# A change to a kernel

A Trainium2 kernel in raw Bass. Each change is traced through the code before it is run; then its result is given, and at the end why.

## The inputs

From the reference program:

~~~python
D_MODEL = 1024
BATCH = 1
SEQ = 1024
DEPTH = 2
DEC_BATCH = 8
DEC_SEQ = 4
PAST_LEN = 8192
PAGE_SIZE = 128
MIX_W = D_MODEL
N_MIXERS = 4
BRANCH_W = MIX_W // N_MIXERS
S5_CH = 16
S5_GROUPS = BRANCH_W // S5_CH
S5_STATE = 64
HGRN_HEADS = 4
HGRN_DK = 64
HGRN_DV = BRANCH_W // HGRN_HEADS
MLSTM_HEADS = 4
MLSTM_DH = BRANCH_W // MLSTM_HEADS
RET_HEADS = 4
RET_DK = 32
RET_DV = BRANCH_W // RET_HEADS
ROPE_BASE = 10000.0
CHUNK = 64
EPS = 1e-6
LOGI_PAD = -1e30
PROJ_SIZES = (
    BRANCH_W, BRANCH_W,
    HGRN_HEADS * HGRN_DK, HGRN_HEADS * HGRN_DK, BRANCH_W, BRANCH_W,
    BRANCH_W, BRANCH_W, BRANCH_W, BRANCH_W, MLSTM_HEADS, MLSTM_HEADS, BRANCH_W,
    RET_HEADS * RET_DK, RET_HEADS * RET_DK, BRANCH_W, BRANCH_W,
)
D_IN = sum(PROJ_SIZES)
kernel_name = 'hymba_style_s5_hgrn2_mlstm_retnet_step'
~~~

The reference program's inputs, by name, type and shape:

~~~text
x_prompt: float32 [1, 1024, 1024]
x_sample: float32 [8, 4, 1024]
state_s5_re: float32 [2, 8, 16, 64]
state_s5_im: float32 [2, 8, 16, 64]
state_hgrn: float32 [2, 8, 4, 64, 64]
state_mlstm_C: float32 [2, 8, 4, 64, 64]
state_mlstm_n: float32 [2, 8, 4, 64]
state_mlstm_m: float32 [2, 8, 4]
state_ret: float32 [2, 8, 4, 32, 64]
norm_w: float32 [2, 1024]
w_in: float32 [2, 1024, 3592]
w_out: float32 [2, 1024, 1024]
final_norm_w: float32 [1024]
s5_lambda_re: float32 [2, 16, 64]
s5_lambda_im: float32 [2, 16, 64]
s5_B_re: float32 [2, 16, 64, 16]
s5_B_im: float32 [2, 16, 64, 16]
s5_C_re: float32 [2, 16, 16, 64]
s5_C_im: float32 [2, 16, 16, 64]
s5_D: float32 [2, 256]
s5_log_dt: float32 [2, 16]
s5_w_glu: float32 [2, 256, 256]
hgrn_lb_logits: float32 [2, 256]
mlstm_b_i: float32 [2, 4]
mlstm_b_f: float32 [2, 4]
~~~

## The kernel

This version passes the check below. Parts that the changes do not touch are left out, as marked.

~~~python
from contextlib import ExitStack
import numpy as np
import concourse.bass as bass
from concourse import mybir
F32 = mybir.dt.float32
F32R = mybir.dt.float32r
U8 = mybir.dt.uint8
ALU = mybir.AluOpType
ACT = mybir.ActivationFunctionType
AX = mybir.AxisListType.X
P = 128
D = 1024
KT = D // P
SEQ, DEPTH, NB, DSEQ = 1024, 2, 8, 4
PAST = 8192
HALF = SEQ // 2
TS = NB * DSEQ
W = HALF + TS
WP = HALF + P
CH = 128
NCH = HALF // CH
# ... lines 22 to 39 left out
    def inc(self, key):
        assert key in self.value and key not in self.fired, (self.name, key)
        self.fired.add(key)
        return self.sem, self.unit
# ... lines 44 to 48 left out
    def inc(self):
        self.n += 1
        return self.sem, 1
# ... lines 52 to 57 left out
        self.free = Signal(nc, ctx, name + "_free", uses)
# ... lines 59 to 105 left out
    def project(n, br, after=None):
# ... lines 107 to 261 left out
NL = len(LEVELS)
SLEV = [2, 1]
DLEV = [16, 8, 4, 2, 1]
DB = 32
# ... lines 266 to 313 left out
def trunk_kernel(nc, inp, out, parts=("hg", "ml", "rt", "s5")):
    plan = make_plan(parts)
    ctx = ExitStack()
    with ctx:
# ... lines 318 to 371 left out
        for s, part in plan:
# ... lines 373 to 395 left out
            elif s in mixes and part == "C":
                sample = s[2] == NCH
# ... lines 398 to 404 left out
        psum = ctx.enter_context(nc.psum_tensor("psum", [P, 8, 512], F32))
        PB = [Bank(nc, ctx, f"proj{i}", [k for k in proj_uses if bank_of[k] == i], psum[:, i, :]) for i in range(3)]
        scores = Bank(nc, ctx, "scores", score_keys, psum[:, 3:5, :])
# ... lines 408 to 412 left out
        def C(name):
            at, rows, width = CONST[name]
            return const[0:rows, at:at + width]
        ident = C("ident")
# ... lines 417 to 437 left out
        ST = sb("ST", [P, 4, CH])
# ... lines 439 to 441 left out
        ex = sb("ex", [P, 512])
# ... lines 443 to 447 left out
        QE = sb("QE", [P, NL, 2, CH])
# ... lines 449 to 473 left out
        E = R1.take(10, 2 * CH)
# ... lines 475 to 477 left out
        rq, rk = R1.take(4, W), R1.take(W)
# ... lines 479 to 483 left out
        mq, mk = R2.take(4, W), R2.take(2, W)
# ... lines 485 to 521 left out
        def q_rows(s):
            if s[0] == "hg":
                return E[:, 2:6].rearrange("p l x -> p (l x)")
            if s[1] == 1:
                return hq2.rearrange("p a x -> p (a x)")[:, 0:1024]
            return (mixT[:, 2:4, :] if s[0] == "ml" else xt).rearrange("p a x -> p (a x)")[:, 0:1024]
# ... lines 528 to 624 left out
        act_done = Chain(nc, ctx, "act_done")
        dve_done = Chain(nc, ctx, "dve_done")
# ... lines 627 to 642 left out
        ex_add = signal("ex_add", ml_mixes)
# ... lines 644 to 702 left out
        def before(keys, key, back=1):
# ... lines 704 to 741 left out
        def _(sp):
# ... lines 743 to 770 left out
            def norm_weights(n):
                src = inp["final_norm_w"] if n == "final" else inp["norm_w"][n // 2]
                sp.dma_start(normw[:, :], src.rearrange("(o d) -> o d", o=1).broadcast_to([P, D])).then_inc(*nw_in.inc(n))
# ... lines 774 to 794 left out
            for s, part in plan:
# ... lines 796 to 809 left out
                elif s[0] == "s5set" and part == "s":
                    l = s[1]
                    sp.wait_ge(*set_dve.at(s + ("E",)))
# ... lines 813 to 823 left out
                elif s[0] == "s5" and part == "u":
# ... lines 825 to 837 left out
                    sp.dma_start(sE.rearrange("p r q b -> p (r q b)"), Em[l]).then_inc(*s5_in["E"].inc(s))
# ... lines 839 to 1043 left out
        def _(act):
            act.wait_ge(*pool_setup.at("all"))
            blocks = list(in_blocks)
            def split_high():
# ... lines 1048 to 1052 left out
                for h in range(2):
                    c = weight_half(b, h)
                    nc.scalar.activation(wlo[:, hslot[b], c], wraw[:, wslot[b], c], ACT.Copy, scale=-1.0).then_inc(*wneg_done.inc(b + (h,)))
                c = slice(0, KT * BLOCK[b[1]][2])
                nc.scalar.activation(whi[:, hslot[b], c], wraw[:, wslot[b], c], ACT.Copy).then_inc(*whi_done.inc(b))
            loads = list(w_loads[2:])
            def load_until(i):
                while loads and len(w_loads) - len(loads) <= i:
# ... lines 1061 to 1064 left out
                    else:
# ... lines 1066 to 1068 left out
                        sample = prev + (NCH,)
                        if sample in pieces:
                            act.wait_ge(*PB[bank_of[sample]].full.at(sample))
# ... lines 1072 to 1096 left out
            nc.scalar.activation(param_rows[0:16, 2, :].rearrange("p (a x) -> p a x", a=2), dt_pairs.rearrange("p (a o) -> p a o", o=1).broadcast_to([16, 2, 64]),
                                 ACT.Copy).then_inc(*dt_rows.inc("wide"))
            act.wait_ge(*aux.full.at(("params", -1)))
            nc.scalar.activation(lb[:, 0:4], aux.t[:, 48:52], ACT.Copy).then_inc(*params.inc("lb"))
            nc.scalar.activation(s5v[:, 0:3, :], aux.t[:, 0:48].rearrange("p (k x) -> p k x", k=3), ACT.Copy).then_inc(*params.inc("s5"))
            nc.scalar.activation(s5d[:, :, :], aux.t[:, 52:56].rearrange("p (l j) -> p l j", l=DEPTH), ACT.Copy).then_inc(*params.inc("D"))
            act.wait_ge(*params.at("D"))
            nc.scalar.activation(param_rows[0:1, 0, 0:1], param_rows[0:1, 0, 0:1], ACT.Copy).then_inc(*aux.free.inc(("params", -1)))
# ... lines 1105 to 1108 left out
            def take_piece(k):
# ... lines 1110 to 1122 left out
                if kind == "av":
# ... lines 1124 to 1126 left out
                    if name == "ml_ifg":
                        act.wait_ge(*ml_clear.at(n))
                        nc.scalar.activation(ifc[0:ln, at, :], columns(k, 0, 8)[0][0], ACT.Copy).then_inc(*act_done.inc())
                    moves = gate_moves(k, ps, at, ln)
                    for src, dst, _ in moves:
                        nc.scalar.activation(dst, src, ACT.Copy).then_inc(*act_done.inc())
# ... lines 1133 to 1140 left out
                if name == "hg_f":
                    dsts = by_chunk(hf, k[2], at, ln)
                    for i, (dst, of) in enumerate(dsts):
                        nc.scalar.activation(dst, of(ps), ACT.Copy).then_inc(*(done if i == len(dsts) - 1 else act_done.inc()))
                elif name == "ml_q":
                    act.wait_ge(*ml_clear.at(n))
                    for par in range(2):
                        r = slice(par * 64, par * 64 + 64)
                        nc.scalar.activation(mq[r, 2 * k[2] + par, at:at + ln], ps[r, :], ACT.Copy).then_inc(
                            *(done if par else act_done.inc()))
                elif name == "ml_k":
                    nc.scalar.activation(mk[:, k[2], at:at + ln], ps, ACT.Copy, scale=0.125).then_inc(*done)
                elif name == "ml_v":
                    if tiled(k):
                        for h, (src, _) in enumerate(columns(k, 0, 256)):
                            nc.scalar.activation(mvv[0:ln, at, h, 0:64], src, ACT.Copy).then_inc(*(done if h == 3 else act_done.inc()))
                        return
                    nc.scalar.activation(mvv[0:ln, at, :, 0:64], ps.rearrange("p (h v) -> p h v", h=4), ACT.Copy).then_inc(*done)
# ... lines 1159 to 1161 left out
                elif name == "s5_x":
                    hi = min(at + ln, HALF)
                    parts_ = [(at, hi, 8, 0)] + [(HALF, W, DSEQ, HALF)] * (at + ln > HALF)
                    for a, e, tau, base in parts_:
                        size = HALF if base == 0 else TS
                        dst = ux[:, k[2], base:base + size].rearrange("p (t b) -> p t b", t=tau)[:, :, (a - base) // tau:(e - base) // tau]
                        nc.scalar.activation(dst, ps[:, a - at:e - at].rearrange("p (b t) -> p t b", t=tau), ACT.Copy).then_inc(
                            *(done if a == parts_[-1][0] else act_done.inc()))
                elif name in ("hg_i", "rt_v"):
                    for src, c in columns(k, 0, 256):
                        nc.scalar.activation((hv if name == "hg_i" else rv)[0:ln, at, c], src, ACT.Copy).then_inc(*(done if c.stop == 256 else act_done.inc()))
            for s, part in plan:
# ... lines 1174 to 1177 left out
                if s[0] == "norm":
                    n, t = s[1], part
                    r = chunk_len(t)
                    for g in range(2):
                        u = ("norm", n, t, g)
                        act.wait_ge(*PB[bank_of[u]].full.at(u))
                        nc.scalar.activation(hhi[:, 4 * g:4 * g + 4, t * P:t * P + r],
                                             PB[bank_of[u]].t.rearrange("p (k c) -> p k c", k=4)[:, :, 0:r],
                                             ACT.Copy).then_inc(*hhi_done.inc((n, t, g)))
# ... lines 1187 to 1198 left out
                elif s[0] == "s5set" and part == "p2":
# ... lines 1200 to 1205 left out
                    nc.scalar.activation(cs, ph, ACT.Sin, scale=-0.5, bias=C("halfpi")).then_inc(*vec_act.inc("sin"))
                elif s[0] == "s5set" and part == "e":
                    l = s[1]
                    act.wait_ge(*aux.full.at(s + ("C",)))
                    for ri in range(2):
                        for a in range(2):
                            src = aux.t[64 * a:64 * a + 64, (2 * ri + a) * P:(2 * ri + a + 1) * P].rearrange("p (q c) -> p q c", q=8)
                            nc.scalar.activation(cCT[64 * a:64 * a + 64, ri], src, ACT.Copy).then_inc(
                                *(aux.free.inc(s + ("C",)) if ri == a == 1 else act_done.inc()))
                elif s[0] == "s5set" and part in SET_PIECES:
                    i = int(part[1])
                    for a in range(1 + (part[0] == "k")):
# ... lines 1218 to 1220 left out
                        if part[0] == "t":
                            nc.scalar.activation(cWT[:, i % 2 * 4:i % 2 * 4 + 4, i // 2, :], bank.t.rearrange("p (q x) -> p q x", q=4), ACT.Copy).then_inc(*bank.free.inc(u))
                        else:
                            nc.scalar.activation(cK[:, 8 * a + 4 * i:8 * a + 4 * i + 4, :], bank.t[0:16, :].rearrange("p (q x) -> p q x", q=4), ACT.Copy).then_inc(*bank.free.inc(u))
                elif s in s5_x0.value and part == "w":
                    act.wait_ge(*upd.full.at(s + ("w",)))
                    for a in range(2):
                        r = slice(64 * a, 64 * a + 64)
                        nc.scalar.activation(sX0[r].rearrange("p r q b -> p r b q"), upd.t[r, P:3 * P].rearrange("p (r b a q) -> p r b a q", r=2, b=NB, a=2)[:, :, :, a, :],
                                             ACT.Copy).then_inc(*(s5_x0.inc(s) if a else act_done.inc()))
                elif s[0] == "s5" and part == "y":
# ... lines 1232 to 1238 left out
                    for i in range(2):
                        nc.scalar.activation(Yall.rearrange("p (t q c) -> p q t c", t=8, q=8)[:, 4 * i:4 * i + 4],
                                             scores.t[:, i, :].rearrange("p (q t c) -> p q t c", q=4, t=8), ACT.Copy).then_inc(
                            *(scores.free.inc(k) if i else act_done.inc()))
                    if odd:
                        for a in range(2):
                            r = slice(64 * a, 64 * a + NB)
                            nc.scalar.activation(Ys[r].rearrange("p (t q c) -> p q t c", t=DSEQ, q=8), upd.t[r, :].rearrange("p (q t c) -> p q t c", q=8, t=DSEQ),
                                                 ACT.Copy).then_inc(*(upd.free.inc(s + ("y",)) if a else act_done.inc()))
                        nc.scalar.activation(state_rows[0:64, 1], aux.t[0:64, 2 * P:4 * P].rearrange("p (r x) -> p r x", r=2), ACT.Copy).then_inc(*s5_rows.inc(s))
                        nc.scalar.activation(state_rows[0:8, 2], aux.t[0:8, 0:2 * P].rearrange("p (r x) -> p r x", r=2), ACT.Copy).then_inc(*aux.free.inc(s + ("y",)))
# ... lines 1250 to 1313 left out
                elif s in mixes and part == "AX":
# ... lines 1315 to 1317 left out
                    for v in ([E[:, 0:8]] if c < NCH else [E[:, 0:2, 0:2 * T], E[:, 7:8, 0:2 * T]]):
# ... lines 1319 to 1321 left out
                    nc.scalar.activation(E[:, 8, 0:2 * T], chunk(hcum, c), ACT.Exp).then_inc(*hg_exp.inc(s))
                    if c == 0:
                        Wn = HALF + TS * (n % 2)
                        act.wait_ge(*gated.at(last_piece[(n, "hg_q")]))
                        past = [m for m in hg_mixes if m[1] < n]
                        if past:
                            act.wait_ge(*hg_prod.at(past[-1]))
                        if ("rt", n - 1, NCH) in samples:
                            act.wait_ge(*ss_new.at(("rt", n - 1, NCH)))
                        for par in range(2):
                            r = slice(par * 64, par * 64 + 64)
                            nc.scalar.activation(hq2[r, par, 0:2 * Wn], hq[r, 0:2 * Wn], ACT.Copy).then_inc(*(hg_pad.inc(n) if par else act_done.inc()))
                elif s in hg_evac.value and part == "P":
# ... lines 1335 to 1344 stand in the diff
                    for g in range(4):
                        r = slice(DB * g, DB * g + DB)
                        nc.scalar.activation(ST[r, :, r], D32[r, :, :], ACT.Copy).then_inc(*(hg_st.inc(s) if g == 3 else act_done.inc()))
                elif s in mixes and part == "B0":
                    br, n, c = s
                    T = chunk_len(c)
                    turn, tk = aux.t, s + ("turn",)
                    if br == "hg" and 0 < c < NCH:
                        act.wait_ge(*upd.full.at((br, n, c - 1, "U")))
                    elif before(mixes, s):
                        act.wait_ge(*y_done.at(before(mixes, s, 2 if br != "hg" and c else 1)))
                    act.wait_ge(*aux.full.at(tk))
                    keys, gains = keys_of(br, c), columns_of(br, c)
                    if br == "ml":
                        nb = 1 if c < NCH else NB
                        g, sp_, em, wk, cs = (gains[:, 4 * i:4 * i + 4] for i in range(5))
                        cs = gains[:, 16:16 + 2 * nb]
                        nc.scalar.activation(gains[0:T, 0:4], turn[0:T, 256:260], ACT.Copy).then_inc(*act_done.inc())
                        nc.scalar.activation(gains[0:T, 4:8], turn[0:T, 260:264], ACT.Exp).then_inc(*act_done.inc())
                        nc.scalar.activation(gains[0:T, 8:12], turn[0:T, 264:268], ACT.Exp, scale=-1.0).then_inc(*act_done.inc())
                        nc.scalar.activation(gains[0:T, 12:16], turn[0:T, 268:272], ACT.Exp).then_inc(*act_done.inc())
                        nc.scalar.activation(cs, turn[:, 272:272 + 2 * nb], ACT.Exp).then_inc(*act_done.inc())
                        act.wait_ge(*act_done.now())
                        for h in range(4):
                            nc.scalar.activation(keys[0:T, h * 64:h * 64 + 64], turn[0:T, h * 64:h * 64 + 64], ACT.Copy,
                                                 scale=gains[0:T, 12 + h:13 + h]).then_inc(*(aux.free.inc(tk) if h == 3 else act_done.inc()))
                        act.wait_ge(*ex_add.at(s))
                        for h in range(4):
                            v = ex[0:T, h * T:h * T + T]
                            nc.scalar.activation(v, v, ACT.Exp, bias=gains[0:T, h:h + 1]).then_inc(*(ex_exp.inc(s) if h == 3 else act_done.inc()))
                    elif br == "hg":
                        nc.scalar.activation(gains[0:T, 0:4], turn[0:T, 256:260], ACT.Copy).then_inc(*act_done.inc())
                        nc.scalar.activation(keys[0:T, :], turn[0:T, 0:256], ACT.Copy).then_inc(*aux.free.inc(tk))
                    else:
                        nc.scalar.activation(keys[0:T, 0:128], turn[0:T, 0:128], ACT.Copy).then_inc(*aux.free.inc(tk))
                elif s in mixes and part == "D":
# ... lines 1381 to 1387 left out
                    nc.scalar.activation(mixT[:, mix_rows(br, n)[0]:mix_rows(br, n)[1] + 1, cols(c)],
                                         aux.t[:, 0:256].rearrange("p (j t) -> p j t", j=2)[:, :, 0:T], ACT.Copy).then_inc(*aux.free.inc(mk_))
# ... lines 1390 to 1395 left out
        def _(dve):
# ... lines 1397 to 1431 left out
            def take_piece(k):
# ... lines 1433 to 1460 left out
                if q:
                    for h in range(4):
                        r = slice(32 * h, 32 * h + 32)
                        nc.vector.tensor_tensor(rq[r, h, at:at + ln], a[r, :], b[r, :], ALU.add).then_inc(*dve_done.inc())
                else:
                    nc.vector.tensor_tensor(rk[:, at:at + ln], a, b, ALU.add).then_inc(*dve_done.inc())
# ... lines 1467 to 1488 left out
            for s, part in plan:
# ... lines 1490 to 1504 left out
                elif s[0] == "proj" and part[0] == "mm":
                    n = s[1]
                    if part[1] == pieces_of_block(n, "ml_ifg")[0]:
# ... lines 1508 to 1511 left out
                        nc.vector.memset(mq, 0.0).then_inc(*dve_done.inc())
                        nc.vector.memset(mvv[:, :, :, 64:65], 1.0).then_inc(*ml_clear.inc(n))
                    if part[1] == (n, "rt_qk", 0, 0):
# ... lines 1515 to 1518 left out
                        nc.vector.memset(rq, 0.0).then_inc(*dve_done.inc())
# ... lines 1520 to 1522 left out
                elif s[0] == "s5set" and part in ("p", "p2", "p3", "e", "e2", "e3", "b", "va", "vb", "wa", "wb"):
# ... lines 1524 to 1645 left out
                    if part in ("e", "e2", "e3"):
# ... lines 1647 to 1666 left out
                        nc.vector.memset(small[0:1, 57:58], 0.0).then_inc(*set_dve.inc(s + ("E",)))
                    elif part == "b":
# ... lines 1669 to 1672 left out
                        dve.wait_ge(*aux.free.at(s + ("C",)))
# ... lines 1674 to 1694 left out
                elif s[0] == "s5" and part in ("w", "w2", "w3"):
# ... lines 1696 to 1706 left out
                    if part == "w":
                        dve.wait_ge(*s5_in["E"].at(s))
# ... lines 1709 to 1800 left out
                elif s[0] == "hgpre":
# ... lines 1802 to 1812 left out
                    for lo, hi, at in ((0, HALF, 0), (HALF, 2 * HALF, 0), (2 * HALF, 2 * W, HALF))[:2 + n % 2]:
                        nc.vector.tensor_tensor_scan(hcum[:, lo:hi], C("reset")[:, at:at + hi - lo], hcum[:, lo:hi], 0.0, ALU.mult, ALU.add).then_inc(*dve_done.inc())
# ... lines 1815 to 1820 left out
                elif s[0] == "mlpre" and part is None:
# ... lines 1822 to 1835 left out
                    nc.vector.tensor_tensor_scan(cum, C("reset")[0:4, 0:Wn], lf, 0.0, ALU.mult, ALU.add).then_inc(*dve_done.inc())
                    settle()
                    first = slice(HALF, W, DSEQ)
# ... lines 1839 to 1855 left out
                    for lo, hi, w, prev in ((0, HALF, CH, mp), (HALF, W, DSEQ, m0))[:1 + n % 2]:
                        k = (hi - lo) // w
                        nc.vector.tensor_tensor(per_chunk(SP_, lo, hi, w), per_chunk(A_, lo, hi, w),
                                                prev[:, :].rearrange("p (c o) -> p c o", o=1).broadcast_to([4, k, w]), ALU.add).then_inc(*dve_done.inc())
                        nc.vector.tensor_tensor(per_chunk(WK_, lo, hi, w), per_chunk(G_, lo, hi, w),
                                                per_chunk(A_, lo, hi, w)[:, :, w - 1:w].broadcast_to([4, k, w]), ALU.add).then_inc(*dve_done.inc())
                    settle()
                    nc.vector.memset(small[0:4, 62:63], 0.0).then_inc(*pre_dve.inc(s + (0,)))
                elif s in mixes and part == "A0":
                    n, c = s[1:]
                    T, cc = chunk_len(c), cols(c)
# ... lines 1867 to 1870 left out
                    for i, w in [*enumerate(levels(c)), (7, None)]:
                        blk, at = (2 * w, w) if w else ((CH if c < NCH else DSEQ),) * 2
                        x, e = (v.rearrange("p (m w) -> p m w", w=blk) for v in (chunk(hcum, c), E[:, i, 0:2 * T]))
                        nc.vector.tensor_tensor(e, x, x[:, :, at - 1:at].broadcast_to([P, 2 * T // blk, blk]), ALU.subtract).then_inc(
                            *(dve_done.inc() if w else hg_diff.inc(s)))
                    nc.vector.tensor_tensor(E[:, 9, 0:2 * T], chunk(hq, c), chunk(hk, c), ALU.mult).then_inc(*dve_done.inc())
                elif s in mixes and part == "A1":
                    n, c = s[1:]
                    T, cc = chunk_len(c), cols(c)
# ... lines 1880 to 1883 left out
                    nc.vector.tensor_copy(hdec[:, c % 2, :, 0:nb], E[:, 8, 0:2 * T].rearrange("p (j t) -> p j t", j=2)[:, :, L - 1:T:L]).then_inc(*dve_done.inc())
                    for i, w in enumerate(levels(c)):
                        ks = [halves(v, w)[:, :, 0] for v in (E[:, i, 0:2 * T], chunk(hk, c))]
                        nc.vector.tensor_tensor(ks[0], ks[0], ks[1], ALU.mult).then_inc(*dve_done.inc())
                    nc.vector.tensor_tensor(E[:, 7, 0:2 * T], E[:, 7, 0:2 * T], chunk(hk, c), ALU.mult).then_inc(*dve_done.inc())
# ... lines 1889 to 1892 left out
                    for i, w in enumerate(levels(c)):
                        e2 = E[:, i, 0:2 * T].rearrange("p (o m g w) -> p o m g w", o=1, g=2, w=w)[:, :, :, 1].broadcast_to([P, 2, T // w, w])
                        nc.vector.tensor_tensor(QE[:, i, :, 0:T].rearrange("p a (m w) -> p a m w", w=w), e2,
# ... lines 1896 to 1900 left out
                    nc.vector.tensor_tensor(decayed_q(c), E[:, 8, 0:2 * T].rearrange("p (o x) -> p o x", o=1).broadcast_to([P, 2, 2 * T]),
                                            q2, ALU.mult).then_inc(*hg_qd.inc(s))
                elif s in hg_mixes and part == "P":
# ... lines 1904 to 1908 left out
                        dve.wait_ge(*hg_st.at(past[-1]))
                    if c == NCH:
                        dve.wait_ge(*outb.full.at(before(mixes, s)))
                    dve.wait_ge(*scores.full.at(s + (0,)))
                    ls = DLEV if c < NCH else SLEV
                    for i, w in enumerate(ls):
                        if i:
                            settle()
                        if i == len(ls) - 1 and c < NCH:
                            dve.wait_ge(*hg_evac.at(s))
# ... lines 1919 to 1925 stand in the diff
                    settle()
                    m = len(DLEV) * 16
                    nc.vector.copy_predicated(dt[0:T, :, 0:DB], cm[0:T, m:m + DB].rearrange("p (o t) -> p o t", o=1).broadcast_to([T, 4, DB]),
                                              small[0:T, 0:4].rearrange("p (h o) -> p h o", o=1).broadcast_to([T, 4, DB])).then_inc(*hg_pred.inc(s))
                elif s in mixes and part == "B0" and s[0] != "hg":
                    br, n, c = s
                    T = chunk_len(c)
                    prev = before(mixes, s)
                    stt = ST if c < NCH else STs
                    if prev:
# ... lines 1936 to 1953 stand in the diff
                elif s in mixes and part in ("I", "S"):
                    br, n, c = s
                    dv = 65 if br == "ml" else 64
                    v_all = {"hg": hv, "rt": rv}.get(br)
                    def expand(h):
                        vs = (v_all[0:TS, c, h * 64:h * 64 + 64] if v_all is not None else mvv[0:TS, c, h, 0:64])
                        nc.vector.tensor_tensor(vexp[h % 2].rearrange("p (b v) -> p b v", b=NB),
                                                vs.rearrange("p (o v) -> p o v", o=1).broadcast_to([TS, NB, 64]),
                                                C("bmask").rearrange("p (b o) -> p b o", o=1).broadcast_to([TS, NB, 64]), ALU.mult).then_inc(*vexp_done.inc(s + (h,)))
                    if part == "I":
# ... lines 1964 to 1974 left out
                        if s[:2] != ("rt", 1):
                            nc.vector.memset(q_rows(s), 0.0).then_inc(*dve_done.inc())
                        settle()
                        for a in range(2):
                            place = q_rows(s).rearrange("p (j a x) -> p a j x", j=2, a=2)[:, a]
                            src = (decayed_q(NCH)[:, a].rearrange("p (j t) -> p j t", j=2) if br == "hg" else
                                   (rq if br == "rt" else mq).rearrange("p (j a) t -> p a j t", a=2)[:, a, :, HALF:W])
# ... lines 1982 to 1992 left out
                    for j in range(2 if br != "rt" else 0):
                        dec = (hdec[:, c % 2, j, :] if br == "hg" else columns_of(br, c)[:, 16 + NB * j:16 + NB * j + NB])
                        sv = sst[:, j, :, 0:dv]
                        nc.vector.tensor_tensor(sv, sv, dec.rearrange("p (b o) -> p b o", o=1).broadcast_to([P, NB, dv]), ALU.mult).then_inc(*dve_done.inc())
# ... lines 1997 to 2002 left out
                    if br == "rt":
                        nc.vector.tensor_scalar(sst[:, 0, :, 0:64], sst[:, 0, :, 0:64], C("gam")[:, 1:2], None, ALU.mult).then_inc(*dve_done.inc())
# ... lines 2005 to 2008 left out
                    if s[:2] == ("rt", 1):
                        nc.vector.memset(q_rows(s), 0.0).then_inc(*dve_done.inc())
                    settle()
                    nc.vector.memset(small[0:1, 59:60], 0.0).then_inc(*ss_new.inc(s))
                elif s in mixes and part == "N":
                    br, n, c = s
                    T, cc = chunk_len(c), cols(c)
                    nb = 1 if c < NCH else NB
                    prev = before(mixes, s)
                    stt = ST if c < NCH else STs
                    dv = 65 if br == "ml" else 64
                    gains = columns_of(br, c)
                    v_all = {"hg": hv, "rt": rv}.get(br)
                    dve.wait_ge(*outb.full.at(s))
                    if prev:
                        dve.wait_ge(*aux.full.at(prev + ("mixed",)))
                    yf = y[0:T, :, :]
# ... lines 2026 to 2035 stand in the diff
                        den = small[0:T, 32:36]
                        nc.vector.scalar_tensor_tensor(den, ex[0:T, 64:260:65], -1.0, ex[0:T, 64:260:65], ALU.mult, ALU.max).then_inc(*dve_done.inc())
                        nc.vector.scalar_tensor_tensor(yf.rearrange("p h v -> p (h v)").rearrange("p (h v) -> p h v", h=4), mo[0:T, c, :].rearrange("p (h v) -> p h v", h=4), 1.0, num[:, :, 0:64], ALU.add, ALU.mult).then_inc(*dve_done.inc())
                        settle()
                        nc.vector.tensor_tensor(den, den, gains[0:T, 8:12], ALU.max).then_inc(*dve_done.inc())
                        settle()
                        nc.vector.reciprocal(den, den).then_inc(*dve_done.inc())
                        settle()
                        nc.vector.tensor_tensor(yf, yf, den.rearrange("p (h o) -> p h o", o=1).broadcast_to([T, 4, 64]), ALU.mult).then_inc(*dve_done.inc())
# ... lines 2045 to 2058 left out
                    if nb == 1:
                        dve.wait_ge(*upd.full.at(s + ("U",)))
                        if br == "rt":
                            nc.vector.tensor_tensor(S_rt[:, :], S_rt[:, :], upd.t[:, 0:64], ALU.add).then_inc(*dve_done.inc())
                            settle()
                            nc.vector.tensor_scalar(S_rt[:, :], S_rt[:, :], C("gam")[:, 0:1], None, ALU.mult).then_inc(*upd.free.inc(s + ("U",)))
                        else:
                            S = S_hg if br == "hg" else S_ml
                            for j in range(2):
                                dec = hdec[:, c % 2, j, 0:1] if br == "hg" else gains[:, 16 + j:17 + j]
                                nc.vector.scalar_tensor_tensor(S[:, j, :], S[:, j, :], dec, upd.t[:, j * dv:(j + 1) * dv], ALU.mult, ALU.add).then_inc(
# ... lines 2070 to 2075 left out
                    nc.vector.tensor_tensor(yf, yf, rs[0:T, :].rearrange("p (h o) -> p h o", o=1).broadcast_to([T, 4, 64]), ALU.mult).then_inc(*y_done.inc(s))
# ... lines 2077 to 2106 left out
        def _(pe):
            pe.wait_ge(*const_in.at("packed"))
            pe.wait_ge(*dt_rows.at("wide"))
            for k, (rows_, at_) in enumerate(((16, 0), (16, 16), (16, 32), (4, 48), (4, 52))):
                mm = nc.tensor.transpose(aux.t[:, at_:at_ + rows_], param_rows[0:rows_, k, :], ident[0:rows_, 0:rows_])
            mm.then_inc(*aux.full.inc(("params", -1)))
            pe.wait_ge(*pool_setup.at("all"))
            for s, part in plan:
                if s[0] == "norm":
                    for t in [part]:
                        r = chunk_len(t)
                        pe.wait_ge(*h_done.at((s[1], t)))
                        for g in range(2):
# ... lines 2120 to 2122 left out
                            for k in range(4):
                                mm = nc.tensor.transpose(bank.t[:, k * P:k * P + r], tile_rows((s[1], t))[0:r, g, k * P:(k + 1) * P],
                                                         ident[0:r, 0:r])
# ... lines 2126 to 2173 left out
                elif s[0] == "s5set" and part in SET_PIECES:
# ... lines 2175 to 2183 left out
                    else:
                        for q in range(4):
                            for ri in range(2):
                                for a, bank in enumerate(banks):
                                    h = slice(64 * a, 64 * a + 64)
# ... lines 2189 to 2192 left out
                elif s[0] == "s5" and part == "w":
# ... lines 2194 to 2204 left out
                    if odd:
# ... lines 2206 to 2212 left out
                        for ri in range(2):
                            mm = nc.tensor.transpose(upd.t[:, P + P * ri:2 * P + P * ri], state_rows[:, 0, ri, :], ident)
                        mm.then_inc(*upd.full.inc(s + ("w",)))
                elif s[0] == "s5" and part == "y":
# ... lines 2217 to 2220 left out
                    def both_halves(out, T_cols, b0, X):
                        for q in range(8):
                            for a in range(2):
                                nc.tensor.matmul(out(q, a), U[:, 8 * a + q, b0], sT[:, 8 * a + q, T_cols], start=True, stop=False)
                            for ri in range(2):
                                for a in range(2):
                                    h = slice(64 * a, 64 * a + 64)
                                    v = slice(0, T_cols.stop - T_cols.start)
                                    yield nc.tensor.matmul(out(q, a), X(h, ri, q), V_rows(s[1], h, ri, q)[:, v], start=False, stop=ri == 1)
                    scores.claim(pe, s + (1,))
                    *_, mm = both_halves(lambda q, a: scores.t[64 * a:64 * a + 64, q // 4, q % 4 * P:(q % 4 + 1) * P], slice(0, P), slice(0, 64), lambda h, ri, q: sX[h, ri, q, 0:64])
                    mm.then_inc(*scores.full.inc(s + (1,)))
                    if odd:
                        upd.claim(pe, s + ("y",))
                        *_, mm = both_halves(lambda q, a: upd.t[64 * a:64 * a + NB, q * 64:(q + 1) * 64], slice(64, P), slice(64, 72), lambda h, ri, q: sX0[h, ri, q, :])
                        mm.then_inc(*upd.full.inc(s + ("y",)))
                        aux.claim(pe, s + ("y",))
                        for ri in range(2):
                            nc.tensor.transpose(aux.t[0:8, P * ri:P + P * ri], s5x[:, ri, :], ident)
                            mm = nc.tensor.transpose(aux.t[0:64, 2 * P + P * ri:3 * P + P * ri], sXf[:, ri].rearrange("p b q -> p (b q)"), ident)
                        mm.then_inc(*aux.full.inc(s + ("y",)))
                elif s[0] == "s5" and part == "s":
                    odd = s[1] % 2
                    def turned(out, rows_, nb, steps_):
                        for a in range(2):
                            for t in range(steps_):
                                yield nc.tensor.transpose(out(a, t), rows_[64 * a:64 * a + nb, t * P:(t + 1) * P], ident[64 * a:64 * a + nb, 64 * a:64 * a + nb])
# ... lines 2248 to 2273 left out
                elif s[0] == "mlpre" and part is None:
# ... lines 2275 to 2278 left out
                    for t in range(NCH):
                        for i in range(2):
                            mm = nc.tensor.transpose(scores.t[0:4, i, t * P:(t + 1) * P], ifc[:, t, 4 * i:4 * i + 4], ident)
                    mm.then_inc(*scores.full.inc(s + (0,)))
                    if n % 2:
                        upd.claim(pe, s + ("s",))
                        for i in range(2):
                            mm = nc.tensor.transpose(upd.t[0:4, TS * i:TS * i + TS], ifc[0:TS, NCH, 4 * i:4 * i + 4], ident[0:TS, 0:TS])
                        mm.then_inc(*upd.full.inc(s + ("s",)))
                elif s in mixes and part in ("B0", "I", "C", "S"):
                    br, n, c = s
                    T, cc = chunk_len(c), cols(c)
                    sample = c == NCH
                    stt = ST if c < NCH else STs
                    dv = 65 if br == "ml" else 64
# ... lines 2294 to 2298 left out
                    def q(h):
                        if br == "hg":
                            return decayed_q(c)[:, h % 2, h // 2 * T:h // 2 * T + T]
                        return (rq if br == "rt" else mq)[:, h, cc]
                    def state(h, b=None):
                        j = 0 if br == "rt" else h // 2
                        if b is not None:
                            return sst[:, j, b, 0:dv]
                        return S_rt[:, :] if br == "rt" else (S_hg if br == "hg" else S_ml)[:, j, :]
                    def score_bank(j):
                        scores.claim(pe, s + (j,))
                        if br == "hg":
                            pe.wait_ge(*hg_prod.at(s))
# ... lines 2312 to 2334 stand in the diff
                    if part == "B0":
                        if br == "hg":
                            pe.wait_ge(*hg_prod.at(s))
                        elif br == "rt":
                            pe.wait_ge(*rot_done.at(n))
                        else:
                            pe.wait_ge(*pre_dve.at(("mlpre", n, 0)))
                        if c in (0, NCH):
                            for k in [k for k in pieces if k[0] == n and k[1] in ("hg_i", "rt_v", "ml_v", "ml_k", "ml_q") and k[1][:2] == br]:
                                pe.wait_ge(*PB[bank_of[k]].free.at(k))
                        aux.claim(pe, tk)
                        if br == "rt":
                            mm = nc.tensor.transpose(aux.t[0:T, 0:P], rk[:, cc], ident)
                        else:
                            for j in range(2):
                                src = E[:, 7, j * T:j * T + T] if br == "hg" else mk[:, j, cc]
                                mm = nc.tensor.transpose(aux.t[0:T, j * P:(j + 1) * P], src, ident)
                        if br == "hg":
                            for j in range(2):
                                mm = nc.tensor.matmul(aux.t[0:T, 256 + 2 * j:258 + 2 * j], E[:, 9, j * T:j * T + T], C("headsel"), start=True, stop=True)
                        if br == "ml":
                            for i, slot in enumerate((G_, SP_, M_, WK_)):
                                nc.tensor.transpose(aux.t[0:T, 256 + 4 * i:260 + 4 * i], rows[:, slot, cc], ident[0:4, 0:4])
                            nb = NB if sample else 1
                            for j in range(2):
                                lhs = C("selj")[:, j * P:(j + 1) * P]
                                last = rows[:, SP_, HALF + DSEQ - 1:W:DSEQ] if sample else rows[:, SP_, cc.stop - 1:cc.stop]
# ... lines 2362 to 2379 left out
                    if sample:
# ... lines 2381 to 2390 left out
                    for h in range(4):
                        o = outb.t[0:T, h * dv:(h + 1) * dv]
                        if br != "ml":
                            if sample:
                                for b in range(NB):
                                    nc.tensor.matmul(o, q_rows(s)[:, h * 256 + TS * b:h * 256 + TS * (b + 1)], state(h, b), start=b == 0, stop=False)
                            else:
                                nc.tensor.matmul(o, q(h), state(h), start=True, stop=False)
                        mm = nc.tensor.matmul(o, stt[0:T, h, 0:T], v(h), start=br == "ml", stop=True)
                    mm.then_inc(*outb.full.inc(s))
                    if br == "ml":
# ... lines 2402 to 2413 stand in the diff
                    if not sample:
                        uk = s + ("U",)
                        upd.claim(pe, uk)
                        for h in range(4):
                            p0 = 32 * h if br == "rt" else h % 2 * 64
                            c0 = 0 if br == "rt" else h // 2 * dv
                            mm = nc.tensor.matmul(upd.t[p0:p0 + dk, c0:c0 + dv], keys[0:T, h * dk:(h + 1) * dk], v(h), start=True, stop=True)
                        mm.then_inc(*upd.full.inc(uk))
                    else:
                        if br == "ml":
                            nk = s + ("n",)
                            upd.claim(pe, nk)
                            for h in range(4):
                                p0 = h % 2 * 64
                                mm = nc.tensor.matmul(upd.t[p0:p0 + 64, h // 2 * NB:(h // 2 + 1) * NB], keys[0:T, h * 64:h * 64 + 64], C("bmask"), start=True, stop=True)
                            mm.then_inc(*upd.full.inc(nk))
                elif s in mixes and part == "D":
# ... lines 2431 to 2435 left out
                    for j in range(2):
                        mm = nc.tensor.transpose(aux.t[:, j * P:j * P + T], y[0:T, 2 * j:2 * j + 2, :], ident[0:T, 0:T])
# ... lines 2438 to 2503 left out
~~~

## The check

Each version is built for the chip and then run in the instruction-level simulator with its race detector on. The run must end, and the outputs must be finite and agree with the reference within bounds. A version can fail by a data race, a semaphore race, a deadlock, NaN or inf, wrong values, a read of memory that it has not written, or a refusal by the build. The simulator fills memory that was never written with NaN and refuses most reads of bytes that still belong to an earlier tile.

## Change 1, to the kernel above

~~~diff
--- before.py
+++ after.py
@@ -1335,10 +1335,10 @@
                     act.wait_ge(*scores.full.at(s + (0,)))
                     if before(mixes, s):
                         act.wait_ge(*outb.full.at(before(mixes, s)))
-                    nc.scalar.activation(ST[0:64, :, 64:128], scores.t[0:64, 0, 0:256].rearrange("p (h t) -> p h t", h=4), ACT.Copy).then_inc(*act_done.inc())
+                    nc.scalar.activation(ST[0:64, :, 64:128].rearrange("p (j a) t -> p a j t", a=2), scores.t[0:64, :, 0:128].rearrange("p a (j t) -> p a j t", j=2), ACT.Copy).then_inc(*act_done.inc())
                     for b in range(2):
                         r = slice(64 * b, 64 * b + 32)
-                        nc.scalar.activation(ST[r, :, 64 * b + 32:64 * b + 64], scores.t[r, 0, 256:384].rearrange("p (h t) -> p h t", h=4),
+                        nc.scalar.activation(ST[r, :, 64 * b + 32:64 * b + 64].rearrange("p (j a) t -> p a j t", a=2), scores.t[r, :, 128:192].rearrange("p a (j t) -> p a j t", j=2),
                                              ACT.Copy).then_inc(*(hg_evac.inc(s) if b else act_done.inc()))
                 elif s in hg_evac.value and part == "Q":
                     act.wait_ge(*hg_pred.at(s))
@@ -1919,7 +1919,7 @@
                         m = DLEV.index(w) * 16
                         o = dt[0:T, :, 0:DB].rearrange("p h (n g w) -> p h n g w", g=2, w=w)[:, :, :, 1]
                         mask = cm[0:T, m:m + 16].rearrange("p (o n w) -> p o n w", o=1, w=w).broadcast_to([T, 4, 16 // w, w])
-                        dat = scores.t[0:T, 1, i * 64:(i + 1) * 64].rearrange("p (h n w) -> p h n w", h=4, w=w)
+                        dat = scores.t[0:T, 1, 192 + i * 64:256 + i * 64].rearrange("p (h n w) -> p h n w", h=4, w=w)
                         nc.vector.copy_predicated(o, mask, dat).then_inc(*(scores.free.inc(s + (0,)) if i == len(ls) - 1 else dve_done.inc()))
                     dve.wait_ge(*scores.free.at(s + (0,)))
                     dve.wait_ge(*aux.free.at(s + ("turn",)))
@@ -1936,18 +1936,18 @@
                         dve.wait_ge(*outb.full.at(prev))
                     if br == "rt":
                         dve.wait_ge(*scores.full.at(s + (0,)))
-                        mask = (C("causal") if c < NCH else C("causal_s")).rearrange("p (o t) -> p o t", o=1).broadcast_to([T, 4, T])
-                        nc.vector.tensor_tensor(stt[0:T, :, 0:T], scores.t[0:T, 0, 0:4 * T].rearrange("p (h t) -> p h t", h=4), mask,
-                                                ALU.mult).then_inc(*scores.free.inc(s + (0,)))
+                        mask = (C("causal") if c < NCH else C("causal_s")).rearrange("p (o u t) -> p o u t", o=1, u=1).broadcast_to([T, 2, 2, T])
+                        nc.vector.tensor_tensor(stt[0:T, :, 0:T].rearrange("p (a i) t -> p a i t", a=2),
+                                                scores.t[0:T, :, 0:2 * T].rearrange("p a (i t) -> p a i t", i=2), mask, ALU.mult).then_inc(*scores.free.inc(s + (0,)))
                         dve.wait_ge(*scores.free.at(s + (0,)))
                         nc.vector.memset(small[0:1, 60:61], 0.0).then_inc(*st_done.inc(s))
                     else:
                         dve.wait_ge(*scores.full.at(s + (0,)))
-                        mask = (C("cneg") if c < NCH else C("cneg_s")).rearrange("p (o t) -> p o t", o=1).broadcast_to([T, 4, T])
-                        e4 = ex[0:T, 0:4 * T].rearrange("p (h t) -> p h t", h=4)
-                        nc.vector.tensor_tensor(e4, scores.t[0:T, 1, 0:4 * T].rearrange("p (h t) -> p h t", h=4), mask, ALU.add).then_inc(*ex_add.inc(s))
+                        mask = (C("cneg") if c < NCH else C("cneg_s")).rearrange("p (o u t) -> p o u t", o=1, u=1).broadcast_to([T, 2, 2, T])
+                        e4 = ex[0:T, 0:4 * T].rearrange("p (i a t) -> p a i t", i=2, a=2)
+                        nc.vector.tensor_tensor(e4, scores.t[0:T, :, 2 * T:4 * T].rearrange("p a (i t) -> p a i t", i=2), mask, ALU.add).then_inc(*ex_add.inc(s))
                         dve.wait_ge(*ex_exp.at(s))
-                        nc.vector.tensor_tensor(stt[0:T, :, 0:T], e4, scores.t[0:T, 0, 0:4 * T].rearrange("p (h t) -> p h t", h=4),
+                        nc.vector.tensor_tensor(stt[0:T, :, 0:T].rearrange("p (i a) t -> p a i t", a=2), e4, scores.t[0:T, :, 0:2 * T].rearrange("p a (i t) -> p a i t", i=2),
                                                 ALU.mult).then_inc(*scores.free.inc(s + (0,)))
                         dve.wait_ge(*scores.free.at(s + (0,)))
                         nc.vector.memset(small[0:1, 60:61], 0.0).then_inc(*st_done.inc(s))
@@ -2026,10 +2026,11 @@
                     gate = gate_of[br][0:T, c, :].rearrange("p (h v) -> p h v", h=4)
                     if br == "ml":
                         num = ex[0:T, 0:260].rearrange("p (h v) -> p h v", h=4)
+                        by_half = ex[0:T, 0:260].rearrange("p (i a v) -> p a i v", i=2, a=2)
                         dve.wait_ge(*scores.full.at(s + (1,)))
                         dve.wait_ge(*aux.free.at(s + ("turn",)))
-                        nc.vector.tensor_tensor(num, scores.t[0:T, 0, 0:260].rearrange("p (h v) -> p h v", h=4),
-                                                gains[0:T, 4:8].rearrange("p (h o) -> p h o", o=1).broadcast_to([T, 4, 65]), ALU.mult).then_inc(*scores.free.inc(s + (1,)))
+                        nc.vector.tensor_tensor(by_half, scores.t[0:T, :, 0:130].rearrange("p a (i v) -> p a i v", i=2),
+                                                gains[0:T, 4:8].rearrange("p (i a o) -> p a i o", a=2, o=1).broadcast_to([T, 2, 2, 65]), ALU.mult).then_inc(*scores.free.inc(s + (1,)))
                         dve.wait_ge(*scores.free.at(s + (1,)))
                         nc.vector.tensor_tensor(num, num, outb.t[0:T, 0:260].rearrange("p (h v) -> p h v", h=4), ALU.add).then_inc(*outb.free.inc(s))
                         dve.wait_ge(*outb.free.at(s))
@@ -2312,23 +2313,30 @@
                             def score(o, i, k0, kn, q0, qn):
                                 return nc.tensor.matmul(o.rearrange("p (a x) -> p a x", a=2), E[:, i, k0:k0 + kn], QE[:, i, :, q0:q0 + qn], start=True, stop=True)
                             top = 2 if c < NCH else 0
+                            def head_score(rows_, at_, i, k0, kn, q0, qn):
+                                for a in range(2):
+                                    r = slice(64 * a, 64 * a + 64)
+                                    nc.tensor.matmul(scores.t[rows_, a, at_:at_ + qn], E[r, i, k0:k0 + kn], QE[r, i, a, q0:q0 + qn], start=True, stop=True)
                             for jj in range(2):
                                 if top:
-                                    score(scores.t[0:64, 0, jj * 128:jj * 128 + 128], 0, jj * T, 64, jj * 64, 64)
+                                    head_score(slice(0, 64), jj * 64, 0, jj * T, 64, jj * 64, 64)
                                     for b in range(2):
-                                        score(scores.t[64 * b:64 * b + 32, 0, 256 + jj * 64:320 + jj * 64], 1, jj * T + 64 * b, 32, jj * 64 + 32 * b, 32)
+                                        head_score(slice(64 * b, 64 * b + 32), 128 + jj * 32, 1, jj * T + 64 * b, 32, jj * 64 + 32 * b, 32)
                                 for i in range(top, len(levels(c))):
                                     for g in range(T // DB):
-                                        mm = score(scores.t[DB * g:DB * g + DB, 1, (i - top) * 64 + jj * 32:(i - top) * 64 + jj * 32 + 32], i,
+                                        mm = score(scores.t[DB * g:DB * g + DB, 1, 192 + (i - top) * 64 + jj * 32:224 + (i - top) * 64 + jj * 32], i,
                                                    jj * T + DB * g, DB, jj * T // 2 + 16 * g, 16)
                         elif br == "rt":
-                            mm = nc.tensor.matmul(scores.t[0:T, 0, 0:4 * T].rearrange("p (h t) -> p h t", h=4), rk[:, cc], rq[:, :, cc], start=True, stop=True)
+                            for a in range(2):
+                                r = slice(64 * a, 64 * a + 64)
+                                mm = nc.tensor.matmul(scores.t[0:T, a, 0:2 * T].rearrange("p (i t) -> p i t", i=2), rk[r, cc], rq[r, 2 * a:2 * a + 2, cc], start=True, stop=True)
                         else:
                             for i in range(2):
-                                nc.tensor.matmul(scores.t[0:T, 0, i * 2 * T:(i + 1) * 2 * T].rearrange("p (h t) -> p h t", h=2),
-                                                 mk[:, i, cc], mq[:, 2 * i:2 * i + 2, cc], start=True, stop=True)
+                                for a in range(2):
+                                    r = slice(64 * a, 64 * a + 64)
+                                    nc.tensor.matmul(scores.t[0:T, a, i * T:(i + 1) * T], mk[r, i, cc], mq[r, 2 * i + a, cc], start=True, stop=True)
                             for h in range(4):
-                                mm = nc.tensor.matmul(scores.t[0:T, 1, h * T:(h + 1) * T], ident[:, h:h + 1].broadcast_to([P, T]),
+                                mm = nc.tensor.matmul(scores.t[0:T, h % 2, (2 + h // 2) * T:(3 + h // 2) * T], ident[:, h:h + 1].broadcast_to([P, T]),
                                                       wide_rows[:, A_, cc], start=True, stop=True)
                         mm.then_inc(*scores.full.inc(s + (j,)))
                     tk = s + ("turn",)
@@ -2402,12 +2410,15 @@
                         ak = s + (1,)
                         scores.claim(pe, ak)
                         for h in range(4):
-                            o = scores.t[0:T, 0, h * dv:(h + 1) * dv]
-                            if sample:
-                                for b in range(NB):
-                                    mm = nc.tensor.matmul(o, q_rows(s)[:, h * 256 + TS * b:h * 256 + TS * (b + 1)], state(h, b), start=b == 0, stop=b == NB - 1)
-                            else:
-                                mm = nc.tensor.matmul(o, q(h), state(h), start=True, stop=True)
+                            r = slice(h % 2 * 64, h % 2 * 64 + 64)
+                            if not sample:
+                                mm = nc.tensor.matmul(scores.t[0:T, h % 2, h // 2 * dv:(h // 2 + 1) * dv], q(h)[r], state(h)[r], start=True, stop=True)
+                        for j in range(2 if sample else 0):
+                            for b in range(NB):
+                                for a in range(2):
+                                    h, r = 2 * j + a, slice(64 * a, 64 * a + 64)
+                                    mm = nc.tensor.matmul(scores.t[0:T, a, j * dv:(j + 1) * dv], q_rows(s)[r, h * 256 + TS * b:h * 256 + TS * (b + 1)], state(h, b)[r],
+                                                          start=b == 0, stop=b == NB - 1)
                         mm.then_inc(*scores.full.inc(ak))
                     pe.wait_ge(*aux.free.at(tk))
                     dk = 32 if br == "rt" else 64
~~~

### Trace

1. The hunks, in order.
- H1, ACT part "P": the copies into `ST` read both banks of `scores` (`psum[:, 3:5, :]`, banks 3 and 4), columns 0:128 and 128:192.
- H2, DVE part "P": `dat` moves up 192 columns in bank 4.
- H3, DVE "B0": the rt and ml products read both banks through 4-D views.
- H4, DVE "N": `by_half` of `ex`, reading `scores.t[0:T, :, 0:130]`.
- H5, PE `score_bank`: `head_score` with 64-row operands. The diagonal levels move to bank 4, columns 192 and up. rt and ml scores are split by partition half, and the A_ broadcast goes to bank `h % 2`.
- H6, PE state products for ml are split by half, and the sample loop is reordered to j, b, a.
No semaphore is added or removed.

2. hg layout on PE, c < 4, T=128, top=2.
- Level 0: `head_score(slice(0, 64), jj * 64, ...)` writes partitions 0:64 of bank a, columns 0:64 (jj=0) and 64:128 (jj=1).
- Level 1: partitions 0:32 and 64:96, columns 128:160 and 160:192.
- Diagonal levels, five of them as in `DLEV`, sit in bank 4. i-top=0, jj=0 gives 192:224. i-top=2, jj=1 gives 352:384. i-top=4, jj=1 gives 480:512, which ends exactly at the bank edge.
The ranges are disjoint and in bounds.

3. Head mapping in H1. The destination `"p (j a) t -> p a j t"` gives h=2j+a. The source is bank a, column j*64+t, which is what step 2 wrote. The old column jj*128+a*64 also meant h=2jj+a. Level 1 reads 128+j*32+t and matches. H2 reads 192:256 at i=0 and 448:512 at i=4, equal to the PE ranges. The values line up.

4. Is the 64-row contraction equal to the old 128-row one? `QE[:, i, a]` is a product with the padded query. ACT writes `hq2[r, par, ...]` only on half `par`, so head a has its data on rows 64a:64a+64. The zero fill and the end of the `QE` product are in lines left out. `mq[r, 2 * k[2] + par]` after `memset(mq, 0.0)` puts head 2i+a on half a. `rq[r, h]` with `r = slice(32 * h, 32 * h + 32)` puts heads 2a and 2a+1 in rows 64a:64a+64. All three slices keep the non-zero rows.

5. rt and ml readers. rt: bank a holds heads 2a+i, and the view `(a i)` gives h=2a+i, a match. ml: scores at bank a, column i*T belong to head 2i+a. The broadcast of row h goes to bank h%2, column (2+h//2)*T, at most 4T=512. `e4` as `(i a t)` keeps head h at column h*T of `ex`, where ACT's `ex[0:T, h * T:h * T + T]` expects it. In H4, `by_half` and `gains` both use h=2i+a, and PE wrote bank h%2 at column h//2*65, up to 130. Every view has three free dims. Each DVE instruction has one PSUM tensor input.

6. Accumulation in the sample loop of H6. For j=0, b=0 the two `start` matmuls go to banks 3 and 4, one group per bank. b=1 to 7 accumulate. j=1 starts after j=0 has stopped, so no bank has two groups open. The Trainium skill, "PSUM — Partial Sum Buffer", states that the first flag clears bits and not data, so columns 0:65 survive. This closes at `stop=b == NB - 1`.

7. Row tiles on PE. Operands at rows 0:64 write bank 3 and operands at rows 64:128 write bank 4, in `head_score`, rt, ml and H6 alike. No bank receives both halves. Bank 4 does receive a 64-row tile at row 64 followed directly by full 128-row matmuls. The measured collision concerns different row tiles of one tiling mode, and the Trainium skill does not say what happens across modes. This stays a possible finding, left open.

8. Readers of bank 4 in hg part "P". Do ACT and DVE now meet in one bank? Before the change, ACT read only bank 3 (`scores.t[0:64, 0, 0:256]`) and DVE only bank 4 (`scores.t[0:T, 1, ...]`). Now both read bank 4.
- ACT waits: `scores.full.at(s + (0,))` and `outb.full.at(before(mixes, s))`. It then reads `scores.t[0:64, :, 0:128]`, which is banks 3 and 4, quadrants 0 and 1. Then it reads `scores.t[r, :, 128:192]`, quadrants 0 and 2.
- DVE waits before the loop: `hg_st.at(past[-1])` from an earlier mix and `scores.full.at(s + (0,))`. Further waits may stand in lines 1904 to 1908, which are left out.
- DVE trip i=0, w=16: `copy_predicated` reads bank 4, columns 192:256, partitions 0:128, all four quadrants. Trips 1 to 3 add only `settle()`. Its body is left out; it is a helper local to the DVE block.
- The wait on ACT is `if i == len(ls) - 1 and c < NCH: dve.wait_ge(*hg_evac.at(s))`, so it stands only before trip 4.
ACT signals `hg_evac.inc(s)` after its third copy. ACT first waits on DVE in part "Q" (`hg_pred.at(s)`), after its own reads. So trips 0 to 3 on DVE and the three ACT copies are released by the same `scores.full` increment, with no printed wait between them.

9. Is read against read, at disjoint columns, a conflict? The Trainium skill, "PSUM — Partial Sum Buffer", states that two engines on one bank and quadrant collide. It includes a ScalarE read against a VectorE read, whether they touch the same bytes or disjoint columns. Colliding readers mostly get wrong data. ACT in columns 0:192 and DVE in 192:448 share bank 4 on quadrants 0, 1 and 2. This first arises at the hg mix n=0, c=0, and repeats for every prompt chunk. For c=NCH, top=0 and `head_score` writes nothing for ACT to copy.

10. Remaining places. In ml "B0" and "N" only DVE reads `scores`. ACT works on `ex` in SBUF after `ex_add.at(s)`. The release `scores.free.inc(s + (0,))` in hg still follows `hg_evac.at(s)`, so the next PE claim is ordered after both readers. In `head_score` the increment stays on the last diagonal `mm`. The Trainium skill, "TensorE: Matmul & The Clock Gate", states that matmuls complete in program order, so `scores.full` covers the earlier ones. Tile starts are 0 or 64 for operands and 0, 32, 64 or 96 for outputs. Space is unchanged.

11. Weighing. The index maps, the accumulation groups and the operand placement close, so wrong values and a refusal by the build are not expected. The mixed-mode writes of step 7 are a possible bank conflict on PE. The missing order between ACT's and DVE's reads of bank 4 in steps 8 and 9 holds on every schedule, from the first hg chunk. The doubt is whether the detector counts two reads as a bank conflict. The forecast is a data race, in the form of a PSUM bank conflict on bank 4.

Verdict before the run: it fails with a data race (chance of passing: 27 in 100).

### Result

The version failed with a data race.

~~~text
PsumBankConflict: PSUM bank conflict (core 0): Activation READ(psum) and the earlier DVE READ(psum) both use PSUM bank 4, partitions 0-31, and nothing orders them: the earlier instruction is DVE instruction #241 and engine Activation is only synchronized with DVE instructions through #230.
Prior Instruction I-4277 : DVE CopyPredicated wait:S[scores_full]>=1 out=[dt.float32@D32_set+16:[[128, 128], [32, 4], [1, 16]]] in=[dt.uint8@cm_set:[[112, 128], [0, 4], [1, 16]], dt.float32@psum_set+2240:[[4096, 128], [1, 64]]]  update:S[dve_done]++1
Current Instruction I-1472 : ACT Activation wait:S[scores_full]>=1 out=[dt.float32@ST_set+64:[[512, 64], [128, 2], [256, 2], [1, 64]]] in=[dt.float32@psum_set+1536:[[4096, 64], [512, 2], [1, 128]], 0, 1, 0] func=ActivationFunctionType.Copy  update:S[act_done]++1
~~~

## Trying a fix

Steps 8 and 9 found it: ACT's first `ST` copy (I-1472) and DVE's `CopyPredicated` #241 (I-4277) read bank 4 after the same `scores_full` wait. ACT knows DVE only through #230. The `hg_evac` wait must precede trip 0, keeping the new layout.

~~~diff
--- before.py
+++ after.py
@@ -1915,5 +1915,5 @@
                         if i:
                             settle()
-                        if i == len(ls) - 1 and c < NCH:
+                        if i == 0 and c < NCH:
                             dve.wait_ge(*hg_evac.at(s))
                         m = DLEV.index(w) * 16
~~~

All five DVE trips now follow ACT's third copy, and `scores.free` still comes after both readers. No circular wait is expected: DVE already waited for `hg_evac` in this part, and the printed trips 0 to 3 signal only `dve_done`. Counts and space are unchanged. The remaining risk is a conflict hidden so far, such as the row tiles of step 7 in ml or rt, whose checks may not have been reached. A pass is likely. Chance of passing: 85 in 100.

The patched version passed the check.

The pass confirms that the earlier wait ends the conflict and that the new hg, rt and ml layouts give values within bounds in the simulator (the patched version was not run on a chip). It cures the fault and keeps the whole change. It gives up the overlap of trips 0 to 3 with ACT's copies in prompt chunks. No hunk was tested alone.

## Why change 1 failed

The rule is the one of the PSUM page that step 9 cites, and the run agrees with it: accesses by two engines must be ordered per bank and quadrant, for two reads and for disjoint columns too.

Before the change the bank split protected these lines, so a `hg_evac` wait before the last trip was enough.

A run on a chip could be harmed: by that page, reads by two engines that meet in time in one bank and quadrant raise `PSUM_COLLISION` (status 1004) and mostly return wrong data (not run on a chip).

The trace in hindsight. Steps 8 and 9 decided it; two readers do count as a conflict, which settles step 11's doubt.

Step 8's "ACT first waits on DVE in part "Q"" is too broad: by the message ACT is already synchronized with DVE through #230; "Q" is the first printed wait that covers #241.

Steps 2, 4 and 8 rest in part on left-out lines: the level count, the zero fill, and `settle()` with the earlier DVE waits. The patched version's pass supports the hg, rt and ml maps in the simulator.

Step 7 names bank 4 alone, but in ml bank 3 also receives 64-row matmuls followed by 128-row ones (`ident[:, h:h + 1]`, even `h`). The patched version keeps the hg and the ml case, and the check accepts both. On a chip the doubt stays open.

To carry over. When a change moves matmul outputs between PSUM banks, list for each bank and quadrant which engines read or write it, and find the wait that orders each pair of them. Disjoint columns and read-only access do not separate ScalarE from VectorE.
